# A change to a kernel

A Trainium2 kernel in raw Bass. Each change is traced through the code before it is run; then its result is given, and at the end why.

## The inputs

From the reference program:

~~~python
D_MODEL = 1024
BATCH = 1
SEQ = 512
DEPTH = 1
FOX_HEADS = 8
FOX_HEAD_DIM = 64
FOX_WIDTH = FOX_HEADS * FOX_HEAD_DIM
DIFF_HEADS = 4
DIFF_QK_DIM = 64
DIFF_V_DIM = 2 * DIFF_QK_DIM
DIFF_WIDTH = DIFF_HEADS * DIFF_V_DIM
BRANCH_WIDTH = 512
N_BRANCHES = 2
BLOCK_Q = 128
ROPE_THETA = 10000.0
NORM_EPS = 1e-6
SUBLN_EPS = 1e-5
SPLIT_SIZES = [
    FOX_WIDTH,
    FOX_WIDTH,
    FOX_WIDTH,
    FOX_HEADS,
    FOX_WIDTH,
    DIFF_HEADS * 2 * DIFF_QK_DIM,
    DIFF_HEADS * 2 * DIFF_QK_DIM,
    DIFF_WIDTH,
    DIFF_WIDTH,
    N_BRANCHES * D_MODEL,
]
N_IN = sum(SPLIT_SIZES)
SPLIT_POINTS = [int(v) for v in np.cumsum(SPLIT_SIZES)[:-1]]
MEM_LEN = 256
A_HEADS = 8
A_HEAD_DIM = 64
A_WIDTH = A_HEADS * A_HEAD_DIM
MOBA_BLOCK = 256
MOBA_TOPK = 3
Q_BLOCK = 128
G_HEADS = 4
G_WIDTH = D_MODEL - A_WIDTH
G_HEAD_V = G_WIDTH // G_HEADS
G_KEY_WIDTH = G_WIDTH // 2
G_HEAD_K = G_KEY_WIDTH // G_HEADS
G_GATE_RANK = 16
G_GATE_NORM = 16.0
G_CHUNK = 64
X_HEADS = 4
def setup_inputs(seed=0):
    out = dict(first_inputs(seed))
    for name, value in second_inputs(seed + 1).items():
        if name != "x":
            out[name + "_2"] = value
    return out
def setup_inputs(seed=0):
    import zlib
    import numpy as np
    out = dict(_drawn_inputs(seed))
    spreads = {}
    factors = {'b_gate_2': 3.925,
     'g_norm_2': 4.151,
     'norm_xattn_2': 8.0,
     'norm_mem_2': 8.0,
     'norm_mlp_2': 6.568}
    for name, (base, spread) in spreads.items():
        noise = np.random.default_rng([zlib.crc32(name.encode()), seed]).standard_normal(out[name].shape)
        drawn = base * np.exp(spread * noise) if base else spread * noise
        out[name] = __import__('jax').numpy.asarray(drawn.astype(out[name].dtype))
    for name, factor in factors.items():
        out[name] = (out[name] * factor).astype(out[name].dtype)
    return out
~~~

## The kernel

This version passes the check below. Parts that the changes do not touch are left out, as marked.

~~~python
from contextlib import ExitStack
import math
import numpy as np
import concourse.bass as bass
from concourse import mybir
F32 = mybir.dt.float32
F32R = mybir.dt.float32r
BF16 = mybir.dt.bfloat16
I32 = mybir.dt.int32
ALU = mybir.AluOpType
ACT = mybir.ActivationFunctionType
AX = mybir.AxisListType.X
P = 128
T = 512
NT = T // P
# ... lines 16 to 18 left out
HD = 64
# ... lines 20 to 24 left out
PT_STRIDE = 384
PT_COLS = PT_STRIDE * 3 + T
P_OFF = [0, 128, 384, 768]
P_COLS = 1280
# ... lines 29 to 33 left out
C1 = {"qa": 0, "ka": 512, "va": 1024, "fa": 1536, "za": 1544, "qb": 2056, "kb": 2568, "vb": 3080, "zb": 3592,
      "gA": 4104, "gB": 5128}
C2 = {"qa": 0, "ka": 512, "va": 1024, "qg": 1536, "kg": 1792, "vg": 2048, "glr": 2560, "rg": 2576}
class Plan:
# ... lines 38 to 105 left out
    def attention(self, name, kind, tiles, per_head, filling):
        for m in range(tiles + 5):
            if fill_ends(filling, m) is not None:
# ... lines 109 to 122 left out
            if values_head(m) is not None:
                self.group(name, kind, per_head)
FILLING = {"fox": [("qa", 2, 0, 4, 2), ("ka", 2, 8, 4, 2), ("za", 0, 16, 5, 4)],
# ... lines 126 to 129 left out
FILL_KIND = {"qa": "AD", "ka": "AD", "za": "A", "zb": "A", "qa2": "AD", "ka2": "AD", "out2g": "D", "xq": "AD",
# ... lines 131 to 133 left out
        self.unit, self.group, self.part, self.place = unit, group, part, place
def filling_at(attention, m):
    place = 0
# ... lines 137 to 142 left out
def fill_ends(attention, m):
    at = filling_at(attention, m)
    return at.place if at is not None and at.part == FILLING[attention][at.unit][3] - 1 else None
def values_head(m):
    return (m - 8) // 4 if m >= 8 and m % 4 == 0 else None
def ends_before(attention, tiles, m, late):
    fill = head = None
    for end in range(max(m - 5, 0), min(m, tiles + 5)):
        if end + late(end) == m:
            fill = fill_ends(attention, end) if fill is None else fill
            head = values_head(end) if head is None else head
# ... lines 154 to 159 left out
        self.banks, self.side, self.splits, self.place = banks, side, splits, place
# ... lines 161 to 168 left out
def make_plan():
# ... lines 170 to 172 left out
    p.t_halves("qa", "AD", 2)
    p.t_halves("ka", "AD", 2)
    p.attention("fox_pv", "AD", 32, 1, "fox")
# ... lines 176 to 211 left out
PLAN = make_plan()
S0 = {"fox": 0, "diff": 32, "moba": 64, "x": 96}
R0 = {"norm1": 0, "fox": 8, "diff": 40, "mix": 56, "moba": 64, "mem": 96, "nx": 100, "x": 108, "nmlp": 124}
H0 = {"norm1": 0, "mix": 4, "mem": 8, "nx": 10, "nmlp": 14}
Q0 = {"norm1": 0, "mix": 4, "mem": 8, "nx": 10, "nmlp": 14, "final": 18}
V0 = {"fox": 0, "diff": 32, "moba": 48, "x": 80}
# ... lines 218 to 239 left out
def two_blocks_kernel(nc, a, out):
# ... lines 241 to 252 left out
    G, K_, ST, AN, DN = PLAN.groups, PLAN.kind, PLAN.group_step, PLAN.act_n, PLAN.dve_n
    U, LAST, RAW, OF_RAW = PLAN.halves, PLAN.half_last_step, PLAN.raw_of, PLAN.half_of_raw
    with ExitStack() as ctx:
# ... lines 256 to 266 left out
        def sb(name, shape, dt):
            return ctx.enter_context(nc.sbuf_tensor(name, shape, dt))
        def sem(name):
            return ctx.enter_context(nc.semaphore(name))
        w_raw = [sb(f"w_raw{i}", [P, HALF], F32) for i in range(2)]
        w_hi = [sb(f"w_hi{i}", [P, HALF], F32R) for i in range(SLOTS)]
        w_lo = [sb(f"w_lo{i}", [P, HALF], F32R) for i in range(SLOTS)]
        B = {}
# ... lines 275 to 298 left out
        B |= region(
            [("pt_hi", [P, 2, PT_COLS], F32R), ("pt_lo", [P, 2, PT_COLS], F32R), ("p0", [P, P_COLS], F32),
             ("px", [P, P_COLS + 2 * T], F32)],
            [("x_m", [P, NT, D], F32), ("h_m", [P, 2, D], F32), ("y_m", [P, NT, D], F32)],
            [("rope_c", small, F32), ("rope_s", small, F32), ("t_a", [P, 2, T], F32), ("t_b", [P, 2, T], F32),
             ("t_c", [P, 2, T], F32), ("t_sq", [P, 4, T], F32), ("t_g", [P, 4, T], F32), ("t_hi", [P, 4, T], F32R)],
            [("pad_t", [P, 2 * T], F32), ("t_lo", [P, 4, T], F32R)],
# ... lines 306 to 311 stand in the diff
             ("xp", [P, NT, MEM], F32)],
            [("pad_n", [P, 4608], F32), ("h_m3", [P, 2, D], F32)],
            [("wd_a", [P, 2, HALF], F32), ("u2", [P, 2, T], F32), ("u3", [P, 2, T], F32),
             ("wd_b", [P, 6, HALF], F32)])
        B |= region(
            [("y_0", [P, NT, T], F32), ("y_1", [P, NT, T], F32)],
            [("gain", [P, 2, D], F32), ("junk", [P, D], BF16), ("junk_y", [P, T], BF16), ("lam_v", [P, 4, HD], F32)],
            [("x_res", [P, NT, D], F32)])
        ident = sb("ident", [P, P], F32)
        flip = sb("flip", [P, P], F32R)
        ones = sb("ones", [P, P], F32)
        ones_r = sb("ones_r", [P, P], F32R)
# ... lines 324 to 330 stand in the diff
        b_gate = sb("b_gate", [P, 2], F32)
        g_gain = sb("g_gain", [P, 1], F32)
        rp_table = sb("rp_table", [P, 8], F32)
        lam_d = sb("lam_d", [P, 2], F32)
        lam_e = sb("lam_e", [P, 2], F32)
        neg_lam = sb("neg_lam", [P, 1], F32)
        minus_half = sb("minus_half", [P, 1], F32)
        eps_n = sb("eps_n", [P, 2], F32)
        act_one = sb("act_one", [P, 1], F32)
        sumsq = sb("sumsq", [P, 26, 2], F32)
        var = sb("var", [P, 26], F32)
        rstd = sb("rstd", [P, 26], F32)
        neg_max = sb("neg_max", [P, 112], F32)
        denom = sb("denom", [P, 112], F32)
        rden = sb("rden", [P, 112], F32)
        g_tail = sb("g_tail", [P, 2, NT], F32)
# ... lines 347 to 357 left out
        act_evac = sem("act_evac")
# ... lines 359 to 369 left out
        s_done = sem("s_done")
        s_max = sem("s_max")
        s_exp = sem("s_exp")
        s_rec = sem("s_rec")
        s_norm = sem("s_norm")
# ... lines 375 to 378 left out
        pool_self = sem("pool_self")
        small_in2 = sem("small_in2")
        gain_in = [sem(f"gain_in{i}") for i in range(6)]
        lam_exp = sem("lam_exp")
        lam_ready = sem("lam_ready")
# ... lines 384 to 389 stand in the diff
        za_silu = sem("za_silu")
        zb_silu = sem("zb_silu")
        ya_gated = sem("ya_gated")
        yb_gated = sem("yb_gated")
        rope_in = sem("rope_in")
# ... lines 395 to 445 left out
        def as_f32(ap):
            return ap.bitcast(F32)
# ... lines 448 to 452 left out
        def queries(place, h):
            return B["qk2"][:, h // 2, 0, h % 2, :] if place == 2 else B["q_st"][:, h, :]
        def keys(place, h):
            return B["qk2"][:, h // 2, 1, h % 2, :] if place == 2 else B["k_hh"][:, h, :]
        def keys_rest(place, h):
            return B["qk2"][:, h // 2, 2, h % 2, :] if place == 2 else B["k_l"][:, h, :]
# ... lines 459 to 469 left out
        bias_places = [B["bias_a"][:, :], B["bias_b"][:, :], c_row[:, :], bias_c[:, :]]
        bias_16 = [place[:, 256 * n:256 * n + 256] for place in bias_places for n in range(place.shape[1] // 256)]
        fox_tmp = B["px"][:, P_COLS:P_COLS + 2 * T].rearrange("p (s t) -> p s t", s=2)
# ... lines 473 to 491 left out
        def source(name, n):
            if name in ("fa", "qa", "ka", "za", "qb", "kb", "zb"):
# ... lines 494 to 505 left out
        def raw_ready(engine, u, off=None):
            r = RAW[u]
            engine.wait_ge(w_loaded[r % 2], 16 * (r // 2 + 1) + (off or HERE).half * 8)
        def split_done(engine, u, off=HERE):
            engine.wait_ge(w_lo_s, u + 1 + off.half)
        def slot_free(engine, u, off=None):
# ... lines 512 to 523 left out
        def down_step(it, n, part=1):
# ... lines 525 to 539 left out
        def _(sp):
            def load_half(u, src, off=None):
# ... lines 542 to 544 left out
                if off is not None:
# ... lines 546 to 571 left out
            for u in range(U["out1"][0], U["mlp"][0]):
# ... lines 573 to 581 left out
                elif u == U["kx"][0]:
                    sp.wait_ge(s_done, S0["moba"] + 32)
# ... lines 584 to 616 left out
            for n, t in enumerate(FINAL_ORDER):
                if n == 2:
                    continue
                cols = slice(0, T) if n == 3 else slice(0, D)
# ... lines 621 to 626 left out
        def _(pool):
# ... lines 628 to 632 left out
            def root(n):
                pool.wait_ge(var_done, n + 1)
                pool.tensor_tensor(rstd[:, n:n + 1], var[:, n:n + 1], minus_half[:, :], ALU.pow)\
                    .then_inc(rstd_done, 1)
            def normalise(v, s, p):
                pool.wait_ge(s_rec, v + 1)
                pool.tensor_scalar(p, p, rden[:, s:s + 1], 1.0, ALU.mult, ALU.mult).then_inc(s_norm, 1)
# ... lines 640 to 646 stand in the diff
                link(pool.affine_select(out=buf, in_=as_f32(buf) if buf.dtype == F32R else buf, compare_op=ALU.not_equal, fill=1.0,
                                        base=base, pattern=[[sign, P]], channel_multiplier=1))
            pool.affine_select(out=future_b[:, :], in_=future_b[:, :], compare_op=ALU.is_ge, fill=FAR, base=0,
                               pattern=[[-1, P]], channel_multiplier=1).then_inc(consts_made, 1)
            for t in range(NT):
                root(N0["norm1"] + t)
            emptied = [0]
            def empty_rows(place, heads):
                for h in heads:
                    other = 64 - 64 * (h % 2)
                    pool.memset(as_f32(keys_rest(place, h)[other:other + 64]), 0.0).then_inc(k_empty, 1)
# ... lines 658 to 664 stand in the diff
                    k = keys(n, 2 * c + head)
                    pool.tensor_copy(k[other:other + 64], k[own:own + 64]).then_inc(k_twice, 1)
                    pool.wait_ge(k_twice, 8 * n + 2 * c + head + 1)
# ... lines 668 to 683 stand in the diff
                    pool.wait_ge(rope_in, 32)
                t_b = B["t_b"][:, c % 2, :]
                pool.tensor_tensor(t_b, t_b, B["rope_s"][:, :], ALU.mult).then_inc(rot_mul, 1)
                pool.wait_ge(rot_mul, c + 1)
                if c >= 6:
# ... lines 689 to 693 left out
            for w in range(16):
                i, n, s = w % 4, P * (w % 4 + 1), S0["diff"] + 2 * w
                pool.wait_ge(s_rec, V0["diff"] + w + 1)
                pool.tensor_scalar(rden[:, s + 1:s + 2], rden[:, s + 1:s + 2], neg_lam[:, :], 1.0, ALU.mult, ALU.mult)\
                    .then_inc(lam_times, 1)
                normalise(V0["diff"] + w, s, B["p0"][:, P_OFF[i]:P_OFF[i] + n])
# ... lines 700 to 702 left out
            for pair in range(2):
                for t in (2 * pair, 2 * pair + 1):
                    r = N0["post"] + t
                    pool.wait_ge(post_var, t + 1)
                    pool.tensor_tensor(rstd[:, r:r + 1], var[:, r:r + 1], minus_half[:, :], ALU.pow)\
# ... lines 708 to 725 left out
            causal_norm("moba", "ka2", 2, (12, 21))
# ... lines 727 to 730 left out
            for m in range(16):
                normalise(V0["x"] + m, S0["x"] + m, B["xp"][:, m % 4, :])
            for t in range(NT):
                root(N0["nmlp"] + t)
            for it in range(FF_CHUNKS):
                for part in range(2):
                    pool.wait_ge(t1_made, 2 * it + part + 1)
                    pool.wait_ge(wd_loaded[2 * B22 + part], 16 * (it + 1))
                    pool.dma_start(wd(B12, part), wd(B22, part), accum_op=ALU.add).then_inc(t3_made[part], 16)
                for part in range(2):
                    pool.wait_ge(t3_made[part], 16 * (it + 1))
                    split_done(pool, down_half(it, 0, part))
                    pool.dma_start(wd(B11, part), wd(B12, part), accum_op=ALU.add).then_inc(t2_made[part], 16)
                for part in range(2):
                    pool.wait_ge(t2_made[part], 16 * (it + 1))
                    split_done(pool, down_half(it, 2, part))
                    pool.dma_start(wd(B21, part), wd(B11, part), accum_op=ALU.add).then_inc(t4_made[part], 16)
# ... lines 748 to 750 left out
        def _(pe):
            def bank(g, cols=T):
                return lin[:, g % 4, 0:cols]
            def claim(g, off=HERE):
# ... lines 755 to 759 left out
                else:
                    pe.wait_ge(act_evac, AN[k] + off.act)
# ... lines 762 to 767 left out
            def few_features(name, rh, rl, parts):
# ... lines 769 to 774 left out
                c = slice(n * parts[0], n * parts[0] + n)
# ... lines 776 to 791 left out
            def t_part(name, n, part, rh, rl, off=HERE, inside=None):
# ... lines 793 to 800 left out
                c = slice(256 * part, 256 * part + 256)
                for k in range(KT):
                    if k == KT // 2 and inside is not None:
# ... lines 804 to 823 left out
            def gate_group(u, g, first, off):
                if first is not None:
                    pe.wait_ge(act_evac, AN[g - 4] + off.act)
# ... lines 827 to 834 left out
            def m_product(name, n, k0, k1, lh, ll, first_k=0, ready=lambda k: None, half=None, tile=None):
                half, tile = n // 4 * 2 if half is None else half, n % 4 if tile is None else tile
                g, u, c = G[name][n], U[name][half], slice(P * tile, P * tile + P)
# ... lines 838 to 861 left out
            def m_quarters(name, u0, g0, lh, ll, off=HERE, tiles=NT, ready=lambda kh: None,
                           tile_ready=lambda t: None, behind=lambda q: None):
                u, g = U[name][u0], G[name][g0]
                for q in range(4):
# ... lines 866 to 869 left out
                    for t in range(tiles):
# ... lines 871 to 873 left out
                        for k in range(2):
                            c = slice(P * t, P * t + P)
# ... lines 876 to 880 left out
                    behind(q)
            def m_pairs(name, u0, g0, lh, ll, between):
                u, g = U[name][u0], G[name][g0]
                for pair in range(2):
                    for q in range(4):
                        split_done(pe, u + q)
                        wh, wl = slots(u + q, 2)
                        for t in (2 * pair, 2 * pair + 1):
                            if q == 0:
                                claim(g + t)
                            for k in range(2):
                                c = slice(P * t, P * t + P)
# ... lines 893 to 899 left out
            def turn_tile(name, t, src):
                pe.wait_ge(h_ready, H0[name] + t + 1)
                for half in range(2):
# ... lines 903 to 907 left out
                    for b in range(4):
                        c = P * (4 * half + b)
                        mm = pe.transpose(turned_bank(r)[:, P * b:P * b + P], src[:, c:c + P], ident[:, :])
                    mm.then_inc(tr_done, 1)
            def turn_probs(r, src, n):
                if r >= 2:
                    pe.wait_ge(tr_lo, r - 1)
# ... lines 915 to 921 stand in the diff
                o = sc[:, s % 2, 0:n]
# ... lines 923 to 928 stand in the diff
                pe.wait_ge(k_twice, 8 * place + 2 * (h // 2) + 2)
            def mask(o, i):
                pe.matmul(o[:, P * i:P * i + P], ident_b[:, :], future_b[:, :], start=False, stop=False)
            def p_tile(i, j):
                c = P_OFF[i] + P * j
                return B["p0"][:, c:c + P]
            def stacked_values(g, g_v, r, h, values):
# ... lines 936 to 938 left out
                for j in range(NT):
                    c = slice(T * j, T * j + T - P * j)
# ... lines 941 to 945 left out
            def x_value_quarter(q):
                split_done(pe, U["vx"][4 + q])
                wh, wl = slots(U["vx"][4 + q], 2)
                for t in range(2):
                    g, c = G["vx"][2 + t], slice(P * t, P * t + P)
# ... lines 951 to 958 left out
            def attention(name, tiles, scores, turn, values):
                for m in range(tiles + 5):
# ... lines 961 to 965 left out
                    if at is not None:
# ... lines 967 to 979 left out
                    if values_head(m) is not None:
# ... lines 981 to 991 left out
            for n in range(2 * WARM):
                pe.matmul(lin[:, 3, 0:P], ident_b[:, :], future_b[:, :], start=True, stop=True)
            for t in range(2):
                turn_tile("norm1", t, B["x_m"][:, t, :])
            def value_block(t, q, lo_last=True):
                u, g = U["va"][q], G["va"][0]
                wh, wl = slots(u, 2)
                o, c = bank(g + t), slice(P * t, P * t + P)
# ... lines 1000 to 1033 left out
            for q in range(2):
                value_block(3, q)
            for pair in range(2):
                for q in range(2, 4):
                    for t in (2 * pair, 2 * pair + 1):
                        value_block(t, q)
# ... lines 1040 to 1055 stand in the diff
            attention("fox", 32, fox_scores, fox_turn,
                      lambda h: stacked_values(G["fox_pv"][h], G["va"][3], R0["fox"] + 4 * h + 4, h, values_of("va")))
            for name in ("qb", "kb"):
                t_groups(name, 0, 4, hh, hl)
            m_quarters("vb", 0, 0, hh, hl)
            def diff_scores(w):
# ... lines 1062 to 1065 left out
                for m in range(2):
                    stacked_scores(S0["diff"] + 2 * w + m, 1, 2 * h + m, i, lambda o, n: mask(o, i))
# ... lines 1068 to 1070 left out
            def diff_values(h):
# ... lines 1072 to 1076 left out
                for j in range(NT):
                    c = slice(T * j, T * j + T - P * j)
# ... lines 1079 to 1084 left out
            pe.wait_ge(s_exp, S0["diff"] + 32)
# ... lines 1086 to 1115 left out
            def cross_scores(pair, part):
# ... lines 1117 to 1119 left out
                for c, i in enumerate(((1, 2, 3), (2, 3, 3))[part]):
                    for h in range(2):
                        rows = slice(HD * h, HD * h + HD)
                        kd, kx = B["g_kd"][rows, pair, :], B["g_kx"][rows, pair]
                        own = [kd[:, P * j:P * j + P] for j in range(3)]
                        key = ((own[0], kx[:, 0], kx[:, 1]), (own[1], kx[:, 2], own[2]))[part][c]
                        mm = pe.matmul(sum_bank(2 * part + h)[:, P * c:P * c + P], key,
                                       B["g_qe"][rows, pair, P * i:P * i + P], start=True, stop=True)
                        if c == 2:
                            mm.then_inc(cross_done, 1)
            def level_products(lev):
                if lev < len(LEVELS):
                    pe.wait_ge(gz_done, lev + 2)
                for pair in range(2):
# ... lines 1134 to 1139 left out
                    for t in range(NT):
                        c = slice(P * t, P * t + P)
                        for h in heads:
                            rows = slice(HD * (h % 2), HD * (h % 2) + HD)
                            if lev < len(LEVELS):
                                z = B["g_z"][rows, lev % 2, pair, c]
                                mm = pe.matmul(later_scores(h, lev)[:, t], z, later_half(z, LEVELS[lev]),
                                               start=True, stop=True)
                            else:
                                mm = pe.matmul(sum_bank(h)[:, c], B["g_k"][rows, pair, c], B["g_q"][rows, pair, c],
# ... lines 1150 to 1178 left out
            m_quarters("va2", 0, 0, hh, hl, behind=rest_of_gla)
# ... lines 1180 to 1182 left out
            def moba_scores(m):
# ... lines 1184 to 1187 left out
                def extra(o, n):
                    for tile in (bias_16[h], bias_16[8 + h]):
                        pe.matmul(o[:, P * near:n], flip[:, :], tile[:, 256 - (n - P * near):256],
                                  start=False, stop=False)
                stacked_scores(S0["moba"] + m, 2, h, i, extra)
            def moba_turn(m):
                pe.wait_ge(s_norm, V0["moba"] + m + 1)
# ... lines 1195 to 1212 left out
            def x_scores(m):
                h, i = m // 4, m % 4
                s = S0["x"] + m
# ... lines 1216 to 1218 left out
                for kk in range(2):
                    f = 2 * h + kk
                    c = slice(P * i, P * i + P)
                    mm = three(sc[:, s % 2, 0:MEM], B["xq_hi"][:, f, c], B["xq_lo"][:, f, c], B["xk_hi"][:, f, :],
                               B["xk_lo"][:, f, :], kk == 0, kk == 1)
                mm.then_inc(s_done, 1)
            def x_turn(m):
                pe.wait_ge(s_norm, V0["x"] + m + 1)
                turn_probs(R0["x"] + m, lambda j: B["xp"][:, m % 4, P * j:P * j + P], 2)
            def x_values(h):
                pe.wait_ge(tr_lo, R0["x"] + 4 * h + 4)
                for dv in range(2):
                    g = G["x_pv"][2 * h + dv]
                    claim(g)
                    for j in range(2):
                        c = slice(256 * h + P * dv, 256 * h + P * dv + P)
# ... lines 1235 to 1244 left out
            def mlp_down(it):
                for n, product in enumerate(DOWN):
                    pe.wait_ge(u_lo_s, UP_SPLITS * it + product.splits)
                    if n == 0:
                        if it == 0:
                            pe.wait_ge(s_exp, S0["x"] + 16)
# ... lines 1251 to 1254 left out
                    elif n == 2:
                        pe.wait_ge(act_evac, AN[G["mlp"][8 * it + 7]])
# ... lines 1257 to 1263 left out
                    def part_of_tile(part, tile):
                        wh, wl = slots(down_half(it, n, part), 2)
                        c = slice(P * tile, P * tile + P)
# ... lines 1267 to 1294 left out
        def _(act):
# ... lines 1296 to 1325 left out
            def q_hi(place, x, c, scale, heads=(0, 1)):
                for head in heads:
                    rows = slice(64 * head, 64 * head + 64)
                    ins = act.activation(queries(place, 2 * c + head)[rows], x[rows], ACT.Copy, scale=scale)
                return ins
            def k_hi(place, x, c, heads=(0, 1)):
                for head in heads:
                    rows = slice(64 * head, 64 * head + 64)
                    ins = act.activation(keys(place, 2 * c + head)[rows], x[rows], ACT.Copy)
# ... lines 1335 to 1370 left out
            def lower_half(g, tmp):
                act.activation(tmp, lin[64:128, g % 4, :], ACT.Copy).then_inc(act_evac, 1)
# ... lines 1373 to 1376 left out
            def copy_lin(g, out, scale=1.0):
                step(g)
                act.activation(out, bank(g), ACT.Copy, scale=scale).then_inc(act_evac, 1)
# ... lines 1380 to 1391 left out
            def values_hi(name, tiles=range(NT)):
                for t in tiles:
# ... lines 1394 to 1396 left out
                    act.activation(out, bank(g).rearrange("p (h d) -> p h d", h=8), ACT.Copy).then_inc(act_evac, 1)
# ... lines 1398 to 1424 left out
            act.activation(B["y_0"][0:8, 3, :], lin[32:40, G["fa"][0] % 4, :], ACT.Copy).then_inc(act_evac, 1)
# ... lines 1426 to 1431 left out
            def queries_hi(name, c):
                step(G[name][c])
                q_hi(place_of(name), bank(G[name][c]), c, HD ** -0.5).then_inc(act_evac, 1)
            def keys_hi(name, c):
                step(G[name][c])
                k_hi(place_of(name), bank(G[name][c]), c).then_inc(act_evac, 1)
# ... lines 1438 to 1465 left out
            def second_head_hi(name, c):
# ... lines 1467 to 1469 left out
                ins.then_inc(act_evac, 1)
# ... lines 1471 to 1487 left out
            attention("fox", 32, fox_hi, causal_exps("fox", R0["fox"]),
                      stacked_out("fox_pv", fox_tmp), fox_fill, lambda end: 2,
                      fox_first, (fox_split,), soon=True)
            act.wait_ge(act_evac, AN[G["za"][3]])
# ... lines 1492 to 1500 left out
            for c in range(8):
# ... lines 1502 to 1505 left out
                for quarter in range(4):
                    rows = slice(32 * quarter, 32 * quarter + 32)
                    other = 32 * (quarter ^ 1)
                    ins = act.activation(B["t_b"][rows, c % 2, :], lin[other:other + 32, g % 4, :], ACT.Copy)
                ins.then_inc(act_evac, 1)
# ... lines 1511 to 1516 left out
            for t in range(NT):
                step(G["vb"][t])
                act.activation(B["v_hl"][:, t, 0:T], bank(G["vb"][t]), ACT.Copy).then_inc(act_evac, 1)
# ... lines 1520 to 1544 left out
            act.wait_ge(act_evac, AN[G["diff_pv"][3]])
# ... lines 1546 to 1550 left out
            act.wait_ge(act_evac, AN[G["zb"][3]])
# ... lines 1552 to 1554 left out
            with act.Fori(0, 2) as it:
                off = gate_offsets(it)
                for c in range(2):
                    g = G["gates"][8 * c]
                    for n in range(4):
                        act.wait_ge(lin_step, ST[g + n] + off.step)
                        act.wait_ge(dve_evac, DN[g - 1] + off.dve)
                        act.activation(B["t_g"][:, n, :], bank(g + n), ACT.Sigmoid).then_inc(act_evac, 1)
# ... lines 1563 to 1568 left out
            def out_tile(j, t):
                g = G["out1"][4 * j + t]
                step(g)
                act.wait_ge(act_evac, AN[g] - 1)
                act.activation(B["junk_y"][:, :], bank(g), ACT.Square, scale=D ** -0.5,
                               accum_out=sumsq[:, N0["post"] + t, j:j + 1]).then_inc(act_evac, 1)
# ... lines 1575 to 1601 left out
            def bias_rows_out():
                act.wait_ge(beta_ready, 1)
                act.dma_start(bias_dram[0:8, :], as_f32(B["beta_hi"][0:8, :])).then_inc(beta_out, 16)
                act.dma_start(bias_dram[8:16, :], as_f32(B["beta_lo"][0:8, :])).then_inc(beta_out, 16)
            def bias_tiles_in():
                act.wait_ge(beta_out, 32)
                with nc.allow_non_contiguous_dma(reason="overlapping rows: entry (p, c) is distance entry 1 + p + c"):
                    first = 0
                    for place in bias_places:
                        n = place.shape[1] // 256
                        src = bass.AP(bias_dram.tensor, first * BIAS_COLS + 1, [[1, P], [BIAS_COLS, n], [1, 256]])
                        act.dma_start(as_f32(place).rearrange("p (h c) -> p h c", h=n), src).then_inc(bias_in, 16)
                        first += n
            step(G["glr"][0])
            act.activation(B["g_x"][0:16, 0, :], lin[32:48, G["glr"][0] % 4, :], ACT.Copy).then_inc(act_evac, 1)
# ... lines 1617 to 1672 left out
            act.wait_ge(act_evac, AN[G["rg"][3]])
# ... lines 1674 to 1737 left out
            for t in range(NT):
                for c in (2 * t, 2 * t + 1):
                    step(G["kx"][c])
                    act.activation(B["xk_hi"][:, c, :], bank(G["kx"][c], MEM), ACT.Copy).then_inc(act_evac, 1)
# ... lines 1742 to 1756 left out
            def x_exps(m):
                if m >= 4:
                    act.wait_ge(tr_done, R0["x"] + m - 3)
                exponentials(S0["x"] + m, B["xp"][:, m % 4, :], MEM)
            def x_hi(m):
# ... lines 1762 to 1765 left out
                if h == 1:
                    act.wait_ge(s_done, S0["x"] + 4)
# ... lines 1768 to 1823 left out
            for it in range(FF_CHUNKS):
                for c in range(8):
# ... lines 1826 to 1828 left out
                    act.activation(u, bank(g), ACT.Relu).then_inc(act_evac, 1)
                    act.wait_ge(act_evac, AN[g])
# ... lines 1831 to 1878 left out
        def _(dve):
# ... lines 1880 to 1900 left out
            def after_scalar(g, off=HERE):
                dve.wait_ge(act_evac, AN[g] + off.act)
            def variance(n, halves=1, done=var_done):
                src = sumsq[:, n, 0:1]
                if halves == 2:
                    dve.scalar_tensor_tensor(var[:, n:n + 1], src, EPS, sumsq[:, n, 1:2], ALU.add, ALU.add)\
                        .then_inc(done, 1)
                else:
                    dve.tensor_scalar(var[:, n:n + 1], src, 1.0 / D, EPS, ALU.mult, ALU.add).then_inc(done, 1)
# ... lines 1910 to 1915 left out
            def turned_half_lo(name, t, half, hi, lo):
                r = R0[name] + 2 * t + half
                k, c = slice(4 * half, 4 * half + 4), slice(P * t, P * t + P)
                dve.wait_ge(tr_hi, r + 1)
                dve.tensor_tensor(lo[:, k, c], turned_bank(r).rearrange("p (b c) -> p b c", b=4),
                                  as_f32(hi[:, k, c]), ALU.subtract).then_inc(tr_lo, 1)
# ... lines 1922 to 1924 left out
            def lo_part(out, x, hi, scale=1.0):
                if scale == 1.0:
                    return dve.tensor_tensor(out, x, as_f32(hi), ALU.subtract)
                return dve.scalar_tensor_tensor(out, x, scale, as_f32(hi), ALU.mult, ALU.subtract)
            def q_lo(place, x, c, scale):
                q0, q1 = queries(place, 2 * c), queries(place, 2 * c + 1)
                lo_part(q0[64:128], x[0:64], q0[0:64], scale)
                return lo_part(q1[0:64], x[64:128], q1[64:128], scale)
            def k_lo(place, x, c):
                for head in range(2):
                    rows = slice(64 * head, 64 * head + 64)
                    ins = lo_part(keys_rest(place, 2 * c + head)[rows], x[rows], keys(place, 2 * c + head)[rows])
# ... lines 1937 to 1943 left out
            def row_max(s, n):
                dve.wait_ge(s_done, s + 1)
# ... lines 1946 to 1949 left out
            def probs_lo(r, m):
                h, i = m // 4, m % 4
                dve.wait_ge(tr_hi, r + 1)
                dve.tensor_tensor(blocks(B["pt_lo"], h % 2, i),
                                  tr[:, r % 2, 0:P * (i + 1)].rearrange("p (j c) -> p j c", c=P),
                                  as_f32(blocks(B["pt_hi"], h % 2, i)), ALU.subtract).then_inc(tr_lo, 1)
            def attention(name, tiles, maxima, lo, inverses, values, fill, late, split, lo_last=False, soon=False):
                for m in range(tiles + 10):
# ... lines 1958 to 1964 left out
                    if k is not None:
                        fill(k)
                    if h is not None:
# ... lines 1968 to 1972 left out
                    for n, one in enumerate(split):
                        k = ends_before(name, tiles, m, lambda end: late(end) + n + 1)[0]
                        if k is not None:
                            one(k)
            def stacked_out(name, tmp):
                def f(h):
                    g = G[name][h]
                    after_scalar(g)
                    dve.tensor_tensor(B["y_0"][64 * (h % 2):64 * (h % 2) + 64, h // 2, :], lin[0:64, g % 4, :],
                                      tmp[0:64, h % 2, :], ALU.add).then_inc(dve_evac, 1)
                return f
            def causal_max(name):
                return lambda m: row_max(S0[name] + m, P * (m % 4 + 1))
# ... lines 1986 to 1988 left out
            def values_lo(name, tiles=range(NT)):
                for t in tiles:
# ... lines 1991 to 1993 left out
                    dve.tensor_tensor(v[:, :, 1, :], bank(g).rearrange("p (h d) -> p h d", h=8),
                                      as_f32(v[:, :, 0, :]), ALU.subtract).then_inc(dve_evac, 1)
# ... lines 1996 to 2013 left out
            def x_norm(t, halves=(0, 1)):
                dve.wait_ge(rstd_done, N0["norm1"] + t + 1)
                c = slice(T * halves[0], T * halves[-1] + T)
# ... lines 2017 to 2042 left out
            for n in range(6, 8):
                h_rest(n)
            split_lo(3)
            for q in range(2):
                next_lo("va", q)
            values_lo("va", range(2))
# ... lines 2049 to 2055 stand in the diff
            pairs = B["lam_v"][:, :, :].rearrange("p (a b) d -> p a b d", b=2)
            link(dve.tensor_tensor(pairs[:, :, 0, :], pairs[:, :, 0, :], pairs[:, :, 1, :], ALU.mult))
            dve.tensor_reduce(lam_d[:, :], pairs[:, :, 0, :], AX, ALU.add).then_inc(lam_ready, 1)
            dve.wait_ge(lam_exp, 1)
            link(dve.scalar_tensor_tensor(neg_lam[:, :], lam_e[:, 1:2], LAM_INIT, lam_e[:, 0:1], ALU.subtract,
                                          ALU.subtract))
# ... lines 2062 to 2068 left out
            dve.scalar_tensor_tensor(fx, lin[0:8, g % 4, :], b_forget[0:8, :], fc, ALU.add, ALU.add).then_inc(dve_evac, 1)
            soft_sum(fx, ft, fa_ln, 1)
            link(dve.tensor_tensor_scan(fc, f_one, fx, 0.0, ALU.mult, ALU.add))
            link(dve.tensor_scalar(c_row[0:8, :], fc, -1.0, None, ALU.mult))
            dve.scalar_tensor_tensor(c_row[32:40, :], fc, -1.0, as_f32(c_row[0:8, :]), ALU.mult, ALU.subtract)\
                .then_inc(c_ready, 1)
            next_lo("fa", 0)
            for c in range(2):
                queries_lo("qa", c)
                next_lo("qa", c)
            keys_lo("ka", 0)
            next_lo("ka", 0)
            keys_lo("ka", 1)
            def fox_lo(m):
                probs_lo(R0["fox"] + m, m)
                if m == 2:
                    next_lo("ka", 1)
            def fox_fill(k):
                if k < 4:
                    (queries_lo, keys_lo)[k // 2](("qa", "ka")[k // 2], 2 + k % 2)
            def fox_split(k):
                if k < 4:
                    next_lo(("qa", "ka")[k // 2], 2 + k % 2)
                else:
                    next_lo("za", k - 4)
            attention("fox", 32, causal_max("fox"), fox_lo,
                      lambda m: invert(S0["fox"] + m), stacked_out("fox_pv", fox_tmp), fox_fill, lambda end: 3,
# ... lines 2096 to 2107 left out
            for c in range(8):
# ... lines 2109 to 2118 left out
                dve.tensor_tensor(x, x, B["t_b"][:, c % 2, :], ALU.add).then_inc(rope_done, 1)
# ... lines 2120 to 2129 left out
            def diff_max(w):
                for m in range(2):
                    row_max(S0["diff"] + 2 * w + m, P * (w % 4 + 1))
            def diff_invert(w):
                s = S0["diff"] + 2 * w
                dve.wait_ge(s_exp, s + 2)
                dve.reciprocal(rden[:, s:s + 2], denom[:, s:s + 2]).then_inc(s_rec, 1)
            def difference(w):
                i, s = w % 4, S0["diff"] + 2 * w
                c = slice(P_OFF[i], P_OFF[i] + P * (i + 1))
                dve.wait_ge(lam_times, w + 1)
                dve.wait_ge(s_norm, V0["diff"] + w + 1)
                dve.scalar_tensor_tensor(B["p0"][:, c], B["px"][:, c], rden[:, s + 1:s + 2], B["p0"][:, c],
                                         ALU.mult, ALU.add).then_inc(pd_done, 1)
            for w in range(16 + 8):
# ... lines 2145 to 2156 left out
                if w >= 3 and fill_ends("diff", w - 3) is not None:
# ... lines 2158 to 2172 left out
            with dve.Fori(0, 2) as it:
                off = gate_offsets(it)
                for c in range(2):
                    for n in range(4):
                        next_lo("gates", 6 * c + n, off)
                    for n in range(2):
                        g = G["gates"][8 * c + 4 + 2 * n]
                        dve.wait_ge(act_evac, AN[g] + off.act)
# ... lines 2181 to 2185 left out
                        dve.tensor_tensor(B["t_c"][:, n, :], B["t_a"][:, n, :], B["t_b"][:, n, :], ALU.add)\
# ... lines 2187 to 2189 left out
                        dve.tensor_tensor(B["m_lo"][:, tile, :], B["t_c"][:, n:n + 1, :],
                                          as_f32(B["m_hi"][:, tile, :]), ALU.subtract).then_inc(mg_lo, 1)
# ... lines 2192 to 2196 left out
            def gained(j, t):
                g, c = G["out1"][4 * j + t], slice(T * j, T * j + T)
# ... lines 2199 to 2204 left out
            def x1_sum(t):
# ... lines 2206 to 2209 left out
                for j in range(2):
                    x, y = (B[name][:, t, T * j:T * j + T] for name in ("x_m", "y_m"))
                    ins = dve.scalar_tensor_tensor(x, y, rstd[:, r:r + 1], x, ALU.mult, ALU.add)
# ... lines 2213 to 2256 left out
            dve.tensor_tensor(B["g_lr"][0:16, :], lin[0:16, G["glr"][0] % 4, :], B["g_x"][0:16, 0, :], ALU.add)\
# ... lines 2258 to 2262 left out
            for dt in range(2):
                g = G["gup"][dt]
                step(g)
                dve.tensor_scalar(B["g_x"][:, dt, :], bank(g), b_gate[:, dt:dt + 1], None, ALU.add)\
# ... lines 2267 to 2271 left out
            for dt in range(2):
                link(dve.tensor_tensor_scan(B["g_b"][:, dt, :], B["g_keep"][:, :], B["g_x"][:, dt, :], 0.0,
                                            ALU.mult, ALU.add))
# ... lines 2275 to 2277 left out
            def level_distance(lev):
# ... lines 2279 to 2281 left out
                middle = first[:, :, s - 1:s].to_broadcast([P, n, s])
# ... lines 2283 to 2295 left out
            def level_scores(lev):
                for h in range(4):
# ... lines 2298 to 2301 left out
                    if lev < len(LEVELS):
                        s = LEVELS[lev]
                        mask = later_half(B["g_mask"][:, lev:lev + 1, :], s)
                        dve.copy_predicated(later_half(own, s), mask.to_broadcast([P, NT, HD // s, s]),
                                            later_scores(h, lev)).then_inc(level_read, 1)
                    else:
                        mask = B["g_mask"][:, lev:lev + 1, :].to_broadcast([P, NT, P])
                        dve.copy_predicated(own, mask, sum_bank(h).rearrange("p (t q) -> p t q", q=P))\
# ... lines 2310 to 2312 left out
            for dt in range(2):
                ins = dve.tensor_tensor(B["g_d"][:, 0, dt, :].rearrange("p (n c) -> p n c", c=P),
                                        last[:, dt].to_broadcast([P, NT, P]), b4[:, dt], ALU.subtract)
            ins.then_inc(gd_done, 1)
            dve.tensor_copy(B["g_d"][:, 1], B["g_b"][:, :, :]).then_inc(gd_done, 1)
            dve.wait_ge(act_evac, AN[G["kg"][1]])
# ... lines 2319 to 2341 left out
            def behind(lev):
# ... lines 2343 to 2379 left out
            def moba_fill(k):
# ... lines 2381 to 2388 left out
                dve.tensor_tensor(x, x, bank(G["out2g"][k - 4]), ALU.add).then_inc(dve_evac, 1)
# ... lines 2390 to 2411 left out
            def add_to_x(g, t, j, off=HERE):
                step(g, off)
                x = B["x_res"][:, t, T * j:T * j + T]
                dve.tensor_tensor(x, x, bank(g), ALU.add).then_inc(dve_evac, 1)
            def moba_part(n):
# ... lines 2417 to 2419 left out
                dve.tensor_tensor(B["x_res"][:, t, c], B["x_acc"][:, t, c], bank(g), ALU.add).then_inc(dve_evac, 1)
# ... lines 2421 to 2559 left out
            def t1_sum(it, part):
# ... lines 2561 to 2564 left out
                dve.tensor_tensor(wd(T1, part), wd(B11, part), wd(B12, part), ALU.add).then_inc(t1_made, 1)
# ... lines 2566 to 2667 left out
~~~

## The check

Each version is built for the chip and then run in the instruction-level simulator with its race detector on. The run must end, and the outputs must be finite and agree with the reference within bounds. A version can fail by a data race, a semaphore race, a deadlock, NaN or inf, wrong values, a read of memory that it has not written, or a refusal by the build. The simulator fills memory that was never written with NaN and refuses most reads of bytes that still belong to an earlier tile.

## Change 1, to the kernel above

~~~diff
--- before.py
+++ after.py
@@ -306,6 +306,7 @@
             [("g_a", [P, 4, PT_COLS], F32), ("g_kd", [P, 2, T], F32), ("pad_k", [P, P_COLS - 2 * T], F32),
              ("g_kx", [P, 2, 3, P], F32)],
             [("s_sq", [P, 4, PT_COLS], F32R)],
+            [("pad_q", [P, 4 * PT_COLS + P_COLS], F32), ("q_one", [P, 2, T], F32R)],
             [("pad_b", [P, 4 * PT_COLS + P_COLS], F32), ("bias_a", [P, 9 * 256], F32R)],
             [("h_m2", [P, 2, D], F32), ("gain2", [P, 2, D], F32), ("junk2", [P, D], BF16),
              ("mem_lo", [P, KT, MEM], F32R), ("xpt_hi", [P, 2 * T], F32R), ("xpt_lo", [P, 2 * T], F32R),
@@ -324,7 +325,6 @@
         bias_c = sb("bias_c", [P, 256], F32R)
         ident_b = sb("ident_b", [P, P], BF16)
         future_b = sb("future_b", [P, P], BF16)
-        pick = sb("pick", [P, 8], F32R)
         c_row = sb("c_row", [P, T], F32R)
         b_forget = sb("b_forget", [P, 1], F32)
         g_subln = sb("g_subln", [P, 1], F32)
@@ -384,6 +384,9 @@
         lam_times = sem("lam_times")
         fa_ln = sem("fa_ln")
         c_ready = sem("c_ready")
+        c_spread = sem("c_spread")
+        q_ones = sem("q_ones")
+        q_copied = sem("q_copied")
         rg_silu = sem("rg_silu")
         k_empty = sem("k_empty")
         k_twice = sem("k_twice")
@@ -640,7 +643,7 @@
             pool.memset(ones[:, :], 1.0).then_inc(ones_made, 1)
             pool.wait_ge(ones_made, 1)
             for buf, value in ((ident[:, :], 0.0), (as_f32(ones_r[:, :]), 1.0), (as_f32(flip[:, :]), 0.0), (ident_b[:, :], 0.0),
-                               (future_b[:, :], 0.0), (as_f32(c_row[:, :]), 0.0), (minus_half[:, :], -0.5),
+                               (future_b[:, :], 0.0), (minus_half[:, :], -0.5),
                                (eps_n[:, 0:1], SUBLN_EPS), (eps_n[:, 1:2], EPS)):
                 link(pool.memset(buf, value))
             for buf, sign, base in ((ident[:, :], -1, 0), (flip[:, :], 1, 1 - P), (ident_b[:, :], -1, 0)):
@@ -658,7 +661,17 @@
                     emptied[0] += 1
                     pool.wait_ge(k_empty, emptied[0])
             pool.wait_ge(rstd_done, N0["norm1"] + 4)
+            for n in range(2):
+                pool.memset(as_f32(B["q_one"][64 - 64 * n:128 - 64 * n, n, :]), 1.0).then_inc(q_ones, 1)
+                pool.wait_ge(q_ones, n + 1)
             empty_rows(0, range(8))
+            def queries_with_ones(h):
+                rows = slice(64 * (h % 2), 64 * (h % 2) + 64)
+                pool.wait_ge(act_evac, AN[G["qa"][h // 2]])
+                if h >= 2:
+                    pool.wait_ge(s_done, S0["fox"] + 4 * (h - 1))
+                pool.tensor_copy(B["q_one"][rows, h % 2, :], queries(0, h)[rows]).then_inc(q_copied, 1)
+                pool.wait_ge(q_copied, h + 1)
             def keys_twice(n, c):
                 for head in range(2):
                     own, other = 64 * head, 64 - 64 * head
@@ -668,16 +681,27 @@
             def keys_of(name, n, c):
                 pool.wait_ge(act_evac, AN[G[name][c]])
                 keys_twice(n, c)
-            def causal_norm(name, keys, place, behind):
+            def causal_norm(name, keys, place, behind, after_tile=lambda m: None):
                 for m in range(32):
                     i, n = m % 4, P * (m % 4 + 1)
                     normalise(V0[name] + m, S0[name] + m, B["p0"][:, P_OFF[i]:P_OFF[i] + n])
                     if m in behind:
                         pool.wait_ge(s_norm, V0[name] + m + 1)
                         keys_of(keys, place, 2 + behind.index(m))
+                    after_tile(m)
+            for h in range(2):
+                queries_with_ones(h)
+            pool.wait_ge(c_ready, 1)
+            for h in range(8):
+                other = 64 - 64 * (h % 2)
+                pool.dma_start(keys_rest(0, h)[other:other + 2], c_row[h:h + 33:32, :]).then_inc(c_spread, 16)
             for c in range(2):
                 keys_of("ka", 0, c)
-            causal_norm("fox", "ka", 0, (12, 16))
+            def next_queries(m):
+                if m % 4 == 3 and m // 4 + 2 < 8:
+                    pool.wait_ge(s_norm, V0["fox"] + m + 1)
+                    queries_with_ones(m // 4 + 2)
+            causal_norm("fox", "ka", 0, (12, 16), next_queries)
             for c in range(8):
                 pool.wait_ge(act_evac, AN[G["qb"][0] + c])
                 if c == 0:
@@ -915,7 +939,7 @@
                 for j in range(n):
                     mm = pe.transpose(tr[:, r % 2, P * j:P * j + P], src(j), ident[:, :])
                 mm.then_inc(tr_done, 1)
-            def stacked_scores(s, place, h, i, extra=None):
+            def stacked_scores(s, place, h, i, extra=None, q_rest=None):
                 if s >= 2:
                     pe.wait_ge(s_exp, s - 1)
                 n = P * (i + 1)
@@ -923,6 +947,8 @@
                 q = queries(place, h)[:, P * i:P * i + P]
                 pe.matmul(o, q, keys(place, h)[:, 0:n], start=True, stop=False)
                 extra(o, n)
+                if q_rest is not None:
+                    q = q_rest
                 pe.matmul(o, q, keys_rest(place, h)[:, 0:n], start=False, stop=True).then_inc(s_done, 1)
             def heads_ready(q, k, h, place):
                 pe.wait_ge(dve_evac, max(DN[G[q][h // 2]], DN[G[k][h // 2]]))
@@ -1040,16 +1066,15 @@
             few_features("fa", hh, hl, (0, 1))
             for name in ("qa", "ka"):
                 t_groups(name, 0, 2, hh, hl)
-            pe.wait_ge(c_ready, 1)
+            pe.wait_ge(q_ones, 2)
             pe.wait_ge(k_empty, 8)
+            pe.wait_ge(c_spread, 16 * 8)
             def fox_scores(m):
                 h, i = m // 4, m % 4
                 if i == 0:
                     heads_ready("qa", "ka", h, 0)
-                def extra(o, n):
-                    mask(o, i)
-                    pe.matmul(o, pick[:, h:h + 1].to_broadcast([P, P]), c_row[:, 0:n], start=False, stop=False)
-                stacked_scores(S0["fox"] + m, 0, h, i, extra)
+                    pe.wait_ge(q_copied, h + 1)
+                stacked_scores(S0["fox"] + m, 0, h, i, lambda o, n: mask(o, i), B["q_one"][:, h % 2, P * i:P * i + P])
             def fox_turn(m):
                 pe.wait_ge(s_norm, V0["fox"] + m + 1)
                 turn_probs(R0["fox"] + m, lambda j: p_tile(m % 4, j), m % 4 + 1)
@@ -2049,7 +2074,6 @@
             next_lo("va", 2)
             values_lo("va", range(2, 4))
             next_lo("va", 3)
-            dve.tensor_tensor(pick[:, :], ident[:, 0:8], ident[:, 32:40], ALU.add)
             dve.wait_ge(small_in, 16 * 5)
             link(dve.tensor_scalar(g_subln[:, :], g_subln[:, :], 1.0 - LAM_INIT, None, ALU.mult))
             dve.wait_ge(small_in2, 16 * 4)
~~~

### Trace

1. The diff in order.
 - Overlay row `pad_q`/`q_one` [P, 2, T] F32R is added.
 - `pick` is dropped; semaphores `c_spread`, `q_ones`, `q_copied` are added.
 - The memset of `c_row` goes.
 - Pool gains two memsets of `q_one`, `queries_with_ones(h)`, eight DMAs from `c_row` into `keys_rest(0, h)`, and a hook in `causal_norm`.
 - `stacked_scores` gains `q_rest`.
 - PE waits on `q_ones`, `c_spread`, `q_copied`; the fox `extra` loses its `pick` product.
 - DVE loses the sum that made `pick`.

2. Placement of `q_one`. PT_COLS is 384*3+512 = 1664. The pad is 4*1664+1280 = 7936 columns, so `q_one` covers 7936 to 8960. `px` starts at the same 7936, and `fox_tmp` starts at 7936+1280 = 9216. `q_one` stays below it, and also above `p0`, which ends at 7936. `x_m` covers 0 to 4096 and `h_m` 4096 to 6144, so the norm1 input is clear. `y_m` (6144 to 10240) overlaps, but its printed use is `x1_sum`, after out1. The row ends inside the region's 10240 columns.

3. Fox arithmetic. For h = 0, `q_one` slot 0 has 1.0 in rows 64 to 127 and `queries(0, 0)[0:64]`, the high part, in rows 0 to 63. `keys_rest(0, 0)` has k_lo in rows 0 to 63, c high in row 64, c low in row 65 and zeros above. The product is q_hi·k_lo + c_hi + c_lo. For h = 1 the halves swap: memset n = 1 covers `[0:64, 1]`, and the DMA targets rows 0 and 1. Head 7 reads `c_row[7:40:32]`, rows 7 and 39, inside the written 0:8 and 32:40. The fox sum is right.

4. Is the missing zero of `c_row` read anywhere? The old reader, the product with `pick` over 128 rows, is gone. The DMAs read only the two written bands. Later use as a bias place is filled by `bias_tiles_in`. No printed read is left uncovered.

5. DMA legality and order. Source and destination are float32r; the Trainium skill's DMA page says a float32r destination always casts and that casts belong to GpSimd, where these are issued. Each `empty_rows` memset is followed by a wait on `k_empty`, so the zeros have landed. `pool.wait_ge(c_ready, 1)` follows DVE's last `c_row` write. PE waits for `16 * 8`, the full total of eight DMAs, so no partial count can satisfy it.

6. Reuse of `q_one`. Head 2 overwrites slot 0 after `s_done >= 4*(2-1) = 4`, which is head 0's four tiles. Head 7 overwrites slot 1 after 24, when head 5's tiles 20 to 23 are done. PE needs `q_copied >= h+1`; Pool waits after each copy, so increments are ordered. No race here.

7. Can Pool and PE block each other? Head 2 is copied after m = 3, and PE wants it at score 8. In general head h needs the normalised tile 4h-5. That tile's exponentials reuse a `p0` place freed by turn 4h-9, well before score 4h under a turn lag of at most five. For head 7: tile 23, turn 19, score 28. qa[2] and qa[3] come from fills beginning at place 0 with four parts each, ending at 3 and 7, before their copies after m = 11 and later. At the start, heads 0 and 1 need only qa[0], and `c_ready` follows from fa, which PE issues before qa. This closes without a cycle.

8. Who reads `keys_rest` next? `keys_rest(place, h)` returns `B["qk2"]` only for `place == 2`; otherwise it is `B["k_l"][:, h, :]`. Place 1 therefore has the same bytes as place 0. The diff attention calls `stacked_scores(S0["diff"] + 2 * w + m, 1, 2 * h + m, i, ...)` with `q_rest` left at None, so its last product is `queries(1, h)` times all 128 rows of `keys_rest(1, h)`.

9. Which rows does place 1 rewrite? `k_lo` writes `keys_rest(...)[rows]` with `rows = slice(64 * head, 64 * head + 64)`, only the head's own half. `keys_twice` writes `keys`, not `keys_rest`. The other half was zero since `empty_rows(0, range(8))`, and the old fox path never changed it. Now rows 64 and 65 (even heads) or 0 and 1 (odd heads) hold c_hi and c_lo. The diff adds no clearing before the diff branch. Lines 689 to 693 are left out; the diff leaves them as they were, and the printed code shows no emptying for place 1.

10. Effect, head 0 in diff. `q_lo` puts the query residual in `q0[64:128]`, so each score gains q_lo[0]*c_hi[j] + q_lo[1]*c_lo[j]. This varies with key j and does not cancel in softmax. With c a running sum of log gates over 512 positions it can reach a few hundred, if gates average near one half. A residual near 1e-5 after the 1/8 scale makes a tilt of some 1e-3 across a row. Everything stays finite. All eight place 1 heads are hit, at every tile.

11. Is it visible to the check? The bound is not printed. The kernel carries high and low parts through its products, which suggests errors of this order matter, and block two has gains raised by factors up to 8. The size remains an estimate, and the Trainium skill does not give the residual size of float32r.

12. Removed `pick` code: the DVE sum had no increment and no wait attached, and its only printed reader is gone. Nothing else hangs on it.

13. Weighing: ordering, space and legality close. The certain defect on every schedule is the stale forget sums in `k_l` read by the diff scores. It is small but systematic, so the forecast is finite wrong values, with some chance that it stays below the bound.

Verdict before the run: it gives wrong values (chance of passing: 32 in 100).

### Result

The version passed the check.

## Why change 1 passed

A near version failed with a data race:

~~~text
RaceCondition: Serialization hazard (Pool instruction with Q7 core 4 reading SBUF partitions 64-79 then Pool instruction with Q7 core 0 reading SBUF partitions 64-79): the earlier instruction is Pool instruction #55 and engine Pool is only synchronized with Pool instructions through #52 when the current instruction issues; two Q7 cores both reading, or both writing, the same 16 SBUF partitions at the same time can corrupt data and hang the Pool engine (seen on trn2 hardware). Make the Pool engine wait for the earlier instruction's completion before it issues the current one.
Earlier instruction:
[cut]
~~~

From that version to this one:

~~~diff
--- before.py
+++ after.py
@@ -664,4 +664,5 @@
             for n in range(2):
                 pool.memset(as_f32(B["q_one"][64 - 64 * n:128 - 64 * n, n, :]), 1.0).then_inc(q_ones, 1)
+                pool.wait_ge(q_ones, n + 1)
             empty_rows(0, range(8))
             def queries_with_ones(h):
@@ -671,4 +672,5 @@
                     pool.wait_ge(s_done, S0["fox"] + 4 * (h - 1))
                 pool.tensor_copy(B["q_one"][rows, h % 2, :], queries(0, h)[rows]).then_inc(q_copied, 1)
+                pool.wait_ge(q_copied, h + 1)
             def keys_twice(n, c):
                 for head in range(2):
@@ -698,4 +700,5 @@
             def next_queries(m):
                 if m % 4 == 3 and m // 4 + 2 < 8:
+                    pool.wait_ge(s_norm, V0["fox"] + m + 1)
                     queries_with_ones(m // 4 + 2)
             causal_norm("fox", "ka", 0, (12, 16), next_queries)
~~~

The near version broke in the Pool queue, where new 64-partition instructions now sit among 128-partition ones. The Q7 cores are counted from an operand's start partition. `normalise` starts at partition 0, so core 4 reads partitions 64-79. An odd head's `pool.tensor_copy(B["q_one"][rows, h % 2, :], queries(0, h)[rows])` starts at 64, so core 0 reads those same partitions.

The near version's message names exactly this shape: "Q7 core 4 reading SBUF partitions 64-79 then ... Q7 core 0", with Pool synchronized only through #52 while the earlier instruction is #55. The likely pair is the normalisation of fox tile 7 and the copy for head 3, the first odd head that `next_queries` issues. The message as printed does not give the operands. `s_rec` and `s_done` waits cover only earlier work.

`pool.wait_ge(s_norm, V0["fox"] + m + 1)` closes that pair. `pool.wait_ge(q_copied, h + 1)` makes Pool wait for each copy before its next instruction, and `pool.wait_ge(q_ones, n + 1)` does so for each memset. Which of these is needed alone was not run.

The deciding rule comes from the message: two cores must not both read, or both write, the same 16 partitions at once. The GPSIMD page supports its premise, that consecutive Pool instructions are no barrier. The simulator pass settles nothing about the chip.

The trace in hindsight. The forecast rested on steps 8 to 10 and 13. Tracing `k_l` was sound: `keys_rest(1, h)` is `B["k_l"]`, and the printed lines show no clearing before the diff scores. Step 13 then called the defect certain, while step 10 supplied "near 1e-5" and "a few hundred" with no measured basis. Even on those figures the effect is a residual times c, added inside the small correction product, and with no bound printed that does not support a forecast of failure. The pass shows that any such term stays within the bounds; its actual size was not run.

Step 6 closed with "Pool waits after each copy, so increments are ordered. No race here." It checked buffer reuse and semaphore order but not which Q7 core serves which partitions. No step quoted `pool.wait_ge(s_norm, V0["fox"] + m + 1)` in `next_queries`. The printed operands, `B["p0"][:, ...]` from partition 0 and `rows` from 64 for odd heads, would have shown why that wait is there.

To carry over. When a Pool instruction starting at another partition is placed beside full-height Pool work, check for a completion wait on both sides, even where the buffers differ. A stale term reached only through a residual needs a supported size before it can carry a forecast of wrong values.
